# A change to a kernel

A Trainium2 kernel in Tile. Each change is traced through the code before it is run; then its result is given, and at the end why.

## The inputs

From the reference program:

~~~python
D_MODEL = 2048
BATCH = 1
SEQ = 256
DEPTH = 2
N_A = DEPTH // 2
N_B = DEPTH - N_A
EPS = 1e-6
D_FF = 4 * D_MODEL
GLA_HEADS = 4
GLA_DK = (D_MODEL // 2) // GLA_HEADS
GLA_DV = D_MODEL // GLA_HEADS
GLA_GATE_RANK = 16
GLA_GATE_TAU = 16.0
GLA_CHUNK = 64
GLA_QK = GLA_HEADS * GLA_DK
GLA_VV = GLA_HEADS * GLA_DV
GLA_IN = 2 * GLA_QK + 2 * GLA_VV + GLA_GATE_RANK
SWA_HEAD_DIM = 64
SWA_Q_HEADS = D_MODEL // SWA_HEAD_DIM
SWA_KV_HEADS = SWA_Q_HEADS // 8
SWA_GROUP = SWA_Q_HEADS // SWA_KV_HEADS
SWA_WINDOW = 128
SWA_BLOCK = 128
kernel_name = "yoco_gla_swa_sink_hybrid"
_drawn_inputs = setup_inputs
def setup_inputs(seed: int = 0) -> dict:
    key = jax.random.key(seed)
    ks = jax.random.split(key, 20)
    n = jax.random.normal
    f = jnp.float32
    D = D_MODEL
    kvw = SWA_KV_HEADS * SWA_HEAD_DIM
    return {
        "x": n(ks[0], (BATCH, SEQ, D), f),
        "norm_mix": 1.0 + 0.02 * n(ks[1], (DEPTH, D), f),
        "norm_mlp": 1.0 + 0.02 * n(ks[2], (DEPTH, D), f),
        "mlp_w1": n(ks[3], (DEPTH, D, D_FF), f) * D ** -0.5,
        "mlp_w2": n(ks[4], (DEPTH, D_FF, D), f) * D_FF ** -0.5,
        "a_w_in": n(ks[5], (N_A, D, GLA_IN), f) * D ** -0.5,
        "a_w_g2": n(ks[6], (N_A, GLA_GATE_RANK, GLA_QK), f) * GLA_GATE_RANK ** -0.5,
        "a_b_g": 0.1 * n(ks[7], (N_A, GLA_QK), f),
        "a_g_o": 1.0 + 0.02 * n(ks[8], (N_A, GLA_DV), f),
        "a_w_o": n(ks[9], (N_A, GLA_VV, D), f) * GLA_VV ** -0.5,
        "kv_norm": 1.0 + 0.02 * n(ks[10], (D,), f),
        "kv_w_k": n(ks[11], (D, kvw), f) * D ** -0.5,
        "kv_w_v": n(ks[12], (D, kvw), f) * D ** -0.5,
        "kv_g_k": 1.0 + 0.02 * n(ks[13], (SWA_HEAD_DIM,), f),
        "b_w_q": n(ks[14], (N_B, D, SWA_Q_HEADS * SWA_HEAD_DIM), f) * D ** -0.5,
        "b_g_q": 1.0 + 0.02 * n(ks[15], (N_B, SWA_HEAD_DIM), f),
        "b_sinks": 0.5 * n(ks[16], (N_B, SWA_Q_HEADS), f),
        "b_w_o": n(ks[17], (N_B, SWA_Q_HEADS * SWA_HEAD_DIM, D), f) * D ** -0.5,
    }
def setup_inputs(seed=0):
    import zlib
    import numpy as np
    out = dict(_drawn_inputs(seed))
    spreads = {}
    factors = {'a_g_o': 5.132, 'kv_norm': 8.0, 'kv_g_k': 8.0, 'b_g_q': 8.0, 'b_sinks': 34.54}
    for name, (base, spread) in spreads.items():
        noise = np.random.default_rng([zlib.crc32(name.encode()), seed]).standard_normal(out[name].shape)
        drawn = base * np.exp(spread * noise) if base else spread * noise
        out[name] = __import__('jax').numpy.asarray(drawn.astype(out[name].dtype))
    for name, factor in factors.items():
        out[name] = (out[name] * factor).astype(out[name].dtype)
    return out
~~~

## The kernel

This version passes the check below. Parts that the changes do not touch are left out, as marked.

~~~python
from contextlib import ExitStack
import concourse.bass as bass
import concourse.tile as tile
from concourse import mybir
from concourse.masks import make_identity
from concourse._compat import with_exitstack
F32 = mybir.dt.float32
F32R = mybir.dt.float32r
I32 = mybir.dt.int32
AF = mybir.ActivationFunctionType
ALU = mybir.AluOpType
AX = mybir.AxisListType
PSUM = bass.MemoryType.PSUM
P = 128
T = 256
NT = T // P
D = 2048
KT = D // P
C = 512
NC4 = D // C
EPS = 1e-6
H = 4
DK = 256
DV = 512
RANK = 16
TAU = 16.0
GLR0 = 6144
LEVELS = (64, 32, 16, 8, 4, 2, 1)
HD = 64
NEG = -1.0e30
WS = 3
WHL = 4
WPRI = 60
QPRI = 100
LV = 2
WARM = 11
# ... lines 37 to 42 stand in the diff
@with_exitstack
def yoco_kernel(ctx: ExitStack, tc: tile.TileContext, x, norms, mlp_w1, mlp_w2, a_w_in, w_glr, w_gate, a_g_o, a_w_o,
                kv_w_k, kv_w_v, kv_g_k, b_w_q, b_g_q, b_sinks, b_w_o, out):
    nc = tc.nc
    const = ctx.enter_context(tc.tile_pool(name="const", bufs=1))
    xp = ctx.enter_context(tc.tile_pool(name="xp", bufs=NC4))
    actp = ctx.enter_context(tc.tile_pool(name="actp", bufs=8))
    wp = ctx.enter_context(tc.tile_pool(name="wp", bufs=2))
    sm = ctx.enter_context(tc.tile_pool(name="sm", bufs=2))
    ps = {tag: ctx.enter_context(tc.tile_pool(name=f"ps_{tag}", bufs=n, space=PSUM))
          for tag, n in (("tp", 2), ("ms", 2), ("acc", 4))}
    def bank(shape, tag, dtype=F32):
        return ps[tag].tile(shape, dtype, name=tag, tag=tag)
    def small():
        return bank([P, C], "ms")
    due, now = {}, [0]
    def later(n, fn):
        due.setdefault(now[0] + n, []).append(fn)
    def tick():
        now[0] += 1
        for fn in due.pop(now[0], ()):
            fn()
    def mm(o, l, r, start=True, stop=True, **kw):
        nc.tensor.matmul(o, lhsT=l, rhs=r, start=start, stop=stop, **kw)
# ... lines 67 to 73 left out
    with tc.high_priority(offset=WPRI):
        nc.scalar.dma_start(out=gT, in_=norms)
    G_MIX0, G_MIX1, G_MLP0, G_MLP1, G_KV = (gT[:, KT * i:KT * (i + 1)] for i in range(5))
    idle = bank([P, P], "ms")
    for _ in range(WARM):
        mm(idle, ones, ones)
    warm = const.tile([P, 1], F32, name="warm")
    nc.scalar.copy(out=warm, in_=ones[:, 0:1])
    mhalf = const.tile([P, 8], F32, name="mhalf")
    nc.gpsimd.memset(mhalf, -0.5)
    def halve(ws, o=C, n=2, between=None):
        whs = [wp.tile([P, 2, C], F32R, name="wh", tag="wh", bufs=WHL) for _ in range(2)]
        wl = wp.tile([P, 4, C], F32R, name="wl", tag="wl", bufs=WS)
        with tc.high_priority(offset=WPRI):
            for k in range(0, 4, n):
                wh = whs[k // 2]
                js, ks = slice(k % 2, k % 2 + n), slice(k, k + n)
                with ExitStack() as order:
                    if between:
                        for ins in between(k):
                            order.enter_context(tc.issue_after(ins.ins))
                    w = ws[k // 2] if isinstance(ws, list) else ws[:, ks, :o]
                    h = nc.scalar.copy(out=wh[:, js, :o], in_=w)
                    l = nc.vector.tensor_sub(out=wl[:, ks, :o], in0=w, in1=wh.bitcast(F32)[:, js, :o])
                if between:
                    last[:] = h, l
        return [(whs[k // 2][:, k % 2], wl[:, k]) for k in range(4)]
    def split_w(parts, step=4, queue=nc.sync, between=None):
        ws = wp.tile([P, 4, C], F32, name="ws", tag="ws", bufs=WS)
        with tc.high_priority(offset=WPRI):
# ... lines 104 to 112 left out
    def piece(w, col, n=C):
        return lambda kq: [w[kq * C:(kq + 1) * C, col:col + n]]
    def gemm_mov(src, act, evac, step=4):
        accs = []
        def run(kq):
            if kq == 0:
                accs.extend(bank([P, C], "acc") for _ in range(NT))
            halves = split_w(src(kq), step)
            ah, al, _ = act[kq]
            for k in range(4):
                wh, wl = halves[k]
                for t in reversed(range(NT)):
                    tt = slice(t * P, (t + 1) * P)
                    st, sp = kq == 0 and k == 0, kq == 3 and k == 3
                    mm(accs[t], ah[:, k, tt], wh, st, False, skip_group_check=True)
                    mm(accs[t], ah[:, k, tt], wl, False, False, skip_group_check=True)
                    mm(accs[t], al[:, k, tt], wh, False, sp, skip_group_check=True)
                if k == 1:
                    tick()
            tick()
            if kq == 3:
                for t in reversed(range(NT)):
                    evac(t, accs[t])
        return run
    def gemm_sta(src, act, evac, widths=(P, P, P, P), step=4, first=(nc.sync,)):
        nf = len(widths)
        accs = []
        def run(kq):
            if kq == 0:
                accs.extend(bank([P, 2, T], "acc") for _ in range((nf + 1) // 2))
            halves = split_w(src(kq), step, *(() if kq else first))
            ah, al, _ = act[kq]
            for k in range(4):
                wh, wl = halves[k]
                for f in range(nf):
                    st, sp = kq == 0 and k == 0 and f % 2 == 0, kq == 3 and k == 3
                    o = accs[f // 2][:widths[f], f % 2, :]
                    fs = slice(f * P, f * P + widths[f])
                    mm(o, wh[:, fs], ah[:, k], st, False, skip_group_check=True)
                    mm(o, wl[:, fs], ah[:, k], False, False, skip_group_check=True)
                    mm(o, wh[:, fs], al[:, k], False, sp, skip_group_check=True)
                if k == 1:
                    tick()
            tick()
            if kq == 3:
                for b, acc in enumerate(accs):
                    evac(b, acc)
        return run
    wide_tags = [("acc",) * 4, ("tp", "ms", "tp", "ms")]
    def gemm_wide(src, act, evac, last=False):
# ... lines 163 to 165 left out
        def run(kq):
            if kq == 0:
                accs.extend(bank([P, 2, T], tag) for tag in tags)
            halves = split_w(src(kq))
            ah, _, a = act[kq]
            order = [(k, f) for k in range(4) for f in range(4)]
            if kq == 0:
                order = [(k, 2 * h + f) for h in range(2) for k in range(4) for f in range(2)]
            if last and kq == 3:
                order = [(k, f) for f in range(4) for k in range(4)]
            for i, (k, f) in enumerate(order):
                wh, wl = (w[:, f * P:(f + 1) * P] for w in halves[k])
                mm(accs[f].rearrange("p u t -> p (u t)"), wh, a[:, k].rearrange("p u t -> p (u t)"),
                   kq == 0 and k == 0, False, skip_group_check=True)
                mm(accs[f][:, 1], wl, ah[:, k], False, kq == 3 and k == 3, skip_group_check=True)
                if i == 7:
                    tick()
                if last and kq == 3 and k == 3:
                    evac(f, accs[f])
            tick()
            if kq == 3 and not last:
# ... lines 187 to 192 stand in the diff
    def new_act():
        a = actp.tile([P, 4, 2, T], F32R, name="act", tag="act")
        return a[:, :, 0], a[:, :, 1], a
    def scaled(act, kt, src, gcol):
        ah, al, _ = act
        h = nc.scalar.activation(out=ah[:, kt], in_=src, func=AF.Copy, scale=gcol)
        l = nc.vector.scalar_tensor_tensor(out=al[:, kt], in0=src, scalar=gcol, in1=ah.bitcast(F32)[:, kt],
                                           op0=ALU.mult, op1=ALU.subtract)
        return h, l
    def rsqrt(o, v, src, mul, n):
        nc.vector.tensor_scalar(out=v, in0=src, scalar1=mul, scalar2=EPS, op0=ALU.mult, op1=ALU.add)
        nc.gpsimd.tensor_tensor(out=o, in0=v, in1=mhalf[:, :n], op=ALU.pow)
    def along(rb, r):
        pt = small()
        for t in range(NT):
            rw = sm.tile([P, P], F32, name="rw", tag="rw")
            nc.vector.tensor_scalar(out=rw, in0=ones, scalar1=r[:, t:t + 1], scalar2=None, op0=ALU.mult)
            mm(pt[:, t * P:(t + 1) * P], rw, ident)
        nc.scalar.copy(out=rb, in_=pt[:, :T])
    def twice(rb):
        return rb.rearrange("p (o n) -> p o n", o=1).broadcast_to([P, 2, T])
    xt = [xp.tile([P, 4, T], F32, name="xt", tag="xt") for c in range(NC4)]
    act0 = []
    def load_x(c):
        for k in range(0, 4, 2):
            r = c * C + k * P
            with tc.high_priority(offset=WPRI):
                nc.sync.dma_start(out=xt[c][:, k:k + 2], in_=x[r:r + 2 * P].rearrange("(k p) t -> p k t", p=P))
        act0.append(new_act())
        if c:
            for kt in range(4):
                scaled_x(c, kt)
    def scaled_x(c, kt):
        return scaled(act0[c], kt, xt[c][:, kt], G_MIX0[:, c * 4 + kt:c * 4 + kt + 1])
    def scaled_x0(k):
        if k % 2 == 0:
            with ExitStack() as order:
                for ins in last:
                    order.enter_context(tc.issue_after(ins.ins))
                scaled_x(0, k)
                last[:] = scaled_x(0, k + 1)
        return last
    last = []
    rstd = sm.tile([P, NT], F32, name="rstd", tag="rstd")
    rb = sm.tile([P, T], F32, name="rb", tag="rb")
    ga = ExitStack()
    gp = ga.enter_context(tc.tile_pool(name="gp", bufs=1))
    wx0 = gp.tile([P, 2, C], F32, name="wx0")
    ss, rbq = wx0[:, 0].rearrange("p (a t) -> p a t", a=2), wx0[:, 1, :T]
    rb4, rbq4 = (a.rearrange("p (o t n) -> p o t n", o=1, t=NT).broadcast_to([P, 2, NT, P]) for a in (rb, rbq))
    sqx = []
    def square_x(c):
        if c % 2 == 0:
            sqx.append(actp.tile([P, 2, 4, T], F32, name="sqx", tag="act"))
# ... lines 247 to 266 left out
    g2 = ga.enter_context(tc.tile_pool(name="g2", bufs=2))
# ... lines 268 to 285 left out
    wgh = gp.tile([P, 1024], F32R, name="wgh")
# ... lines 287 to 291 left out
        nc.scalar.copy(out=wgh, in_=wg)
        nc.vector.tensor_sub(out=wgl, in0=wg, in1=wgh.bitcast(F32))
    def glr(acc, n):
        ws = wp.tile([P, KT, P], F32, name="ws", tag="ws", bufs=WS)
        nc.sync.dma_start(out=ws, in_=w_glr.rearrange("(k p) n -> p k n", p=P))
        for j in range(2):
            js = slice(8 * j, 8 * j + 8)
            wh = wp.tile([P, 8, P], F32R, name="wh", tag="wh", bufs=WHL)
# ... lines 300 to 338 left out
        nc.scalar.copy(out=two(bT[c2 // 2], c2 % 2), in_=bp)
    def half(a, s, first, width):
        if width:
            o, ot, last = (0, s, [1, s]) if first else (s, -s, [1, s])
        else:
            o, ot, last = s - 1, 1, [0, s]
# ... lines 345 to 347 left out
        m = g2.tile([P, 2, 4 * P], F32, name="mlev", tag="mlev")
# ... lines 349 to 384 left out
        m = g2.tile([P, NT, 4, P], F32, name="mlev", tag="mlev")
# ... lines 386 to 398 left out
    w_in = a_w_in[0]
    def gemm_k(c, step=4, first=(nc.sync,)):
        def evac_k(b, acc):
            def scale():
                nc.vector.tensor_mul(out=two(kTt[c], b), in0=acc.rearrange("p c (t n) -> p c t n", t=NT), in1=rb4)
            later(7 if c == 0 else 1, scale)
        return gemm_sta(piece(w_in, 1024 + c * C), act0, evac_k, step=step, first=first)
    def gemm_q(c):
        def evac_q(b, acc):
            nc.vector.tensor_mul(out=two(qT[c], b), in0=acc.rearrange("p c (t n) -> p c t n", t=NT), in1=rbq4)
        return gemm_sta(piece(w_in, c * C), act0, evac_q)
    def levels(hp, n):
        later(4, lambda: diag(hp))
        for i, s in enumerate(LEVELS):
            later(n + 2 * i, lambda s=s: level(s, hp))
        later(n + 2 * len(LEVELS), lambda: cross(hp))
    run = gemm_k(0, step=1, first=(nc.scalar, scaled_x0))
    for c in range(NC4):
        load_x(c)
        if c == NC4 - 1:
            rstd_x()
        run(c)
    later(3, load_gate)
    glr(bank([P, 2, T], "tp"), 3)
    for hh in range(2):
        for t in range(NT):
            later(6 + 2 * hh + t, lambda t=t, hh=hh: gate(t, hh))
    for c2 in range(4):
        later(CS + c2, lambda c2=c2: cumsum(c2))
    go_all(gemm_q(0))
    levels(0, CS - 6)
    go_all(gemm_k(1))
    go_all(gemm_q(1))
    levels(1, 1)
    vs, gs = {}, {}
    def mix(h, t, act):
        op = bank([P, DV], "ms")
        if t == 0:
            mm(op, AT[:, 0, h], vs[h, 0])
        else:
            mm(op, AT[:, 2, h], vs[h, 0], True, False)
            mm(op, AT[:, 1, h], vs[h, 1], False, True)
        junk = sm.tile([P, C], F32, name="junk", tag="junk", bufs=1)
        ov = sm.tile([P, 2], F32, name="ov", tag="ov")
        nc.scalar.activation(out=junk, in_=op, func=AF.Square, accum_out=ov[:, 0:1])
        rsqrt(ov[:, 1:2], ov[:, 0:1], ov[:, 0:1], 1.0 / DV, 1)
        og = g2.tile([P, DV], F32, name="og", tag="og")
        nc.vector.scalar_tensor_tensor(out=og, in0=op, scalar=ov[:, 1:2], in1=gs[h, t], op0=ALU.mult, op1=ALU.mult)
        oh = g2.tile([P, DV], F32R, name="oh", tag="oh")
        ol = g2.tile([P, DV], F32R, name="ol", tag="ol")
        nc.scalar.copy(out=oh, in_=og)
        nc.gpsimd.tensor_sub(out=ol, in0=og, in1=oh.bitcast(F32))
        def flip():
            tt = slice(0, P) if t == 0 else slice(T - 1, P - 1, -1)
            for src, dst in ((oh, act[0]), (ol, act[1])):
                tp = bank([P, 4, P], "tp", F32R)
                for k in range(4):
# ... lines 456 to 461 stand in the diff
        us = []
        for c in cs:
            if b == 0:
                xh[c] = new_act()
            u = g2.tile([P, 2, T], F32, name="xu", tag="oh")
            for j in range(2):
                kt = 2 * b + j
                nc.vector.scalar_tensor_tensor(out=u[:, j], in0=xt[c][:, kt], scalar=G_MIX0[:, c * 4 + kt:c * 4 + kt + 1],
                                               in1=rb, op0=ALU.mult, op1=ALU.mult)
            ah, al, _ = xh[c]
            nc.scalar.copy(out=ah[:, bs], in_=u)
            nc.vector.tensor_sub(out=al[:, bs], in0=u, in1=ah.bitcast(F32)[:, bs])
            us.append(u)
        if cs[0]:
            return
        if b == 0:
            pair = actp.tile([P, 2, 2, 4, P], F32R, name="cmb", tag="act")
# ... lines 479 to 539 stand in the diff
        for t in range(NT):
            vs[h, t] = g2.tile([P, DV], F32, name="v", tag="v", bufs=4)
            gs[h, t] = g2.tile([P, DV], F32, name="g", tag="g", bufs=4)
        x11, x21, x12, x22 = vs[h, 0], vs[h, 1], gs[h, 0], gs[h, 1]
# ... lines 544 to 582 stand in the diff
            acto[h] = new_act()
        mix(h, t, acto[h])
    for h in range(H):
        def evac_v(t, acc, h=h):
            v = g2.tile([P, DV], F32, name="v", tag="v", bufs=4)
            nc.scalar.activation(out=v, in_=acc, func=AF.Copy, scale=rstd[:, t:t + 1])
            vs[h, t] = v
        def evac_r(t, acc, h=h):
            g = g2.tile([P, DV], F32, name="g", tag="g", bufs=4)
            nc.scalar.activation(out=g, in_=acc, func=AF.Silu, scale=rstd[:, t:t + 1])
            nc.gpsimd.tensor_mul(out=g, in0=g, in1=go)
            gs[h, t] = g
        if h < 2:
            if h == 2 - 1:
                for n, fn in ((6, (0, 0, 1)), (8, (1, 0, 1)), (11, (0, 2)), (12, (1, 2)), (13, (0, 3)), (14, (1, 3))):
                    later(n, lambda fn=fn: normed(*fn))
            go_all(gemm_mov(piece(w_in, 2048 + h * C), act0, evac_v))
            go_all(gemm_mov(piece(w_in, 4096 + h * C), act0, evac_r))
        else:
            seven_vr(h)
        for t in range(NT):
            later(2 + t, lambda h=h, t=t: mix_head(h, t))
    xs = [None] * NC4
    def turn_x(c):
        tps = [bank([P, 4, P], "tp") for _ in range(NT)]
        for t in range(NT):
            src = xt[c][:, :, :P]
            if t:
                src = g2.tile([P, 4, P], F32, name="xr", tag="og")
                nc.scalar.copy(out=src, in_=xt[c][:, :, T - 1:P - 1:-1])
            for k in range(4):
                nc.tensor.transpose(out=tps[t][:, k, :], in_=src[:, k], identity=ident)
        xs[c] = xp.tile([P, NT, C], F32, name="xs", tag="xt")
        for t in range(NT):
            nc.scalar.copy(out=xs[c][:, t], in_=tps[t].rearrange("p k n -> p (k n)"))
    def back(c, b):
        tp = bank([P, 2, NT, P], "tp")
        for j in range(2):
            for t in range(NT):
                nc.tensor.transpose(out=tp[:, j, t], in_=xs[c][:, t, (2 * b + j) * P:(2 * b + j + 1) * P],
                                    identity=ident)
        return tp.rearrange("p j t n -> p j (t n)")
    def operands(acts, gains, c, b):
        tp = back(c, b)
        for a, g in zip(acts, gains):
            if b == 0:
                a[c] = new_act()
            for j in range(2):
                kt = 2 * b + j
                scaled(a[c], kt, tp[:, j], g[:, c * 4 + kt:c * 4 + kt + 1])
    def add_to(c, acts, gains, sq, r):
        def evac(t, acc):
            nc.vector.tensor_add(out=xs[c][:, t], in0=acc, in1=xs[c][:, t])
            if not gains:
                return
            junk = sm.tile([P, C], F32, name="junk", tag="junk", bufs=1)
            nc.scalar.activation(out=junk, in_=xs[c][:, t], func=AF.Square, accum_out=sq[:, t, c:c + 1])
            if t == 0:
                for b in range(2):
                    later(1 + b, lambda b=b: operands(acts, gains, c, b))
                if c == NC4 - 1:
                    later(1, lambda: rstd_of(r, sq))
        return evac
    def new_norm():
        return (sm.tile([P, NT, NC4], F32, name="sq", tag="sq"), sm.tile([P, NT], F32, name="rstd", tag="rstd"))
    def rstd_of(r, sq):
# ... lines 649 to 658 stand in the diff
        for c, kq in ((0, 0), (0, 1), (1, 0), (1, 1), (0, 2), (1, 2)):
            runs[c](kq)
        assert not due
# ... lines 662 to 673 stand in the diff
        mp = mx.enter_context(tc.tile_pool(name="mp", bufs=2))
        rb = sm.tile([P, T], F32, name="rb", tag="rb")
        later(RS + 2, lambda: along(rb, r))
        rb2 = twice(rb)
        sq, nr = new_norm() if gains else (None, None)
        acts = [{} for _ in gains]
        wide_tags.sort()
        vs = [mp.tile([P, C], F32, name=f"v{n}", bufs=1) for n in range(2)]
        def pause():
            pt = small()
            for i in range(2):
                mm(pt[:, i:i + 1], ident, ones[:, 0:1])
        def new_ops():
            pairs = [actp.tile([P, 2, 2, 4, P], F32R, name="ops", tag="act") for _ in range(2)]
            return [t[:, i] for t in pairs for i in range(2)] + \
                [mp.tile([P, 2, 4, P], F32R, name=f"op{i}", bufs=1) for i in range(3)]
        def combine(op, odd, uf):
            ua, ub = (uf[c] for c in sorted(uf)[-2:]) if odd else (uf[max(uf)], None)
            def half(i, a):
                nc.scalar.copy(out=op[i][:, 0], in_=a)
# ... lines 694 to 698 left out
            if not odd:
                half(0, ua[:, :, :P])
                half(6, less(ua[:, :, :P], ua[:, :, P:]))
                return
            e = less(ua[:, :, P:], ub[:, :, P:])
            s = less(ua[:, :, :P], e)
            half(4, e)
            half(2, less(ub[:, :, :P], s))
            half(5, s)
            half(1, ub[:, :, :P])
            half(3, ub[:, :, P:])
        def seven(w, n, op, us, g, final, acts, gains, sq, nr):
            c0, c1 = 2 * n, 2 * n + 1
            x11, x21, x12, x22 = (xs[c][:, t] for c in (c0, c1) for t in range(NT))
            v = vs[n]
            def block(i, j):
                return w[i * C:(i + 1) * C, (c0 + j) * C:(c0 + j + 1) * C]
            def load(pool, tag, bufs, i, j):
                ws = pool.tile([P, 4, C], F32, name=tag, tag=tag, bufs=bufs)
                with tc.high_priority(offset=WPRI):
                    nc.sync.dma_start(out=ws, in_=block(i, j).rearrange("(k p) n -> p k n", p=P))
                return ws
            def more(ws, i, j):
                with tc.high_priority(offset=WPRI):
                    nc.gpsimd.dma_start(out=ws, in_=block(i, j).rearrange("(k p) n -> p k n", p=P), accum_op=ALU.add)
            banks = {}
            def use(b):
                if b in banks:
                    return banks[b], False
                banks[b] = bank([P, C], {"D": "tp", "E": "ms", "F": "ms"}.get(b, "acc"))
                return banks[b], True
            def product(b, o, ws):
                p, st = use(b)
                halves = halve(ws)
                for k in range(4):
                    wh, wl = halves[k]
                    mm(p, op[o][:, 0, k], wh, st and k == 0, False, skip_group_check=True)
                    mm(p, op[o][:, 0, k], wl, False, False, skip_group_check=True)
                    mm(p, op[o][:, 1, k], wh, False, k == 3, skip_group_check=True)
                tick()
                return p
            def plain(i, j, b0, b1, apart=False):
                halves = split_w([block(i, j)])
                ah, al, _ = us[i]
                ps_ = [use(b) for b in (b0, b1)]
                order = [(k, t) for k in range(4) for t in range(NT)]
                for n, (k, t) in enumerate(sorted(order, key=lambda kt: kt[1]) if apart else order):
                    wh, wl = halves[k]
                    p, st = ps_[t]
                    tt = slice(t * P, (t + 1) * P)
                    mm(p, ah[:, k, tt], wh, st and k == 0, False, skip_group_check=True)
                    mm(p, ah[:, k, tt], wl, False, False, skip_group_check=True)
                    mm(p, al[:, k, tt], wh, False, k == 3, skip_group_check=True)
                    if n % 4 == 3:
                        tick()
            add = lambda o, p: nc.vector.tensor_add(out=o, in0=p, in1=o)
            sub = lambda o, p: nc.vector.tensor_sub(out=o, in0=o, in1=p)
# ... lines 756 to 782 left out
            b12 = load(wp, "ws", WS, 0, 1)
# ... lines 784 to 794 left out
            b21 = load(wp, "ws", WS, 1, 0)
# ... lines 796 to 803 left out
        for g in range(4):
            w = w2[g * D:(g + 1) * D]
            seven_of = 0 if g == 3 and not gains else 2
            us, op, uf = {}, None, {}
            later(1 if g else RS + 5, pause)
            for c in range(NC4):
# ... lines 810 to 814 left out
                def evac_u(f, acc, c=c, ms=ms):
# ... lines 816 to 824 left out
                    bs = slice(f - 1, f + 1)
                    nc.vector.scalar_tensor_tensor(out=m, in0=m, scalar=0.0, in1=rb2, op0=ALU.max, op1=ALU.mult)
                    nc.scalar.activation(out=uf[c][:, bs], in_=m, func=AF.Square)
                    if c >= seven_of:
                        ah, al, _ = us[c]
# ... lines 830 to 855 left out
        nc.scalar.copy(out=xt[c][:, 2 * b:2 * b + 2], in_=back(c, b))
    (actk, actq), rstd = mlp(mlp_w1[0], mlp_w2[0], actm, rm, (G_KV, G_MIX1))
    sa = ExitStack()
    sp = sa.enter_context(tc.tile_pool(name="sp", bufs=1))
    s2 = sa.enter_context(tc.tile_pool(name="s2", bufs=2))
# ... lines 861 to 888 left out
    def head_norm(acc, n, t):
        sq = s2.tile([P, n, HD], F32, name="hsq", tag="hsq")
# ... lines 891 to 895 left out
    def flip(src, n, dst):
        for i in range(0, n, 4):
            tp = bank([P, 4, P], "tp", F32R)
# ... lines 899 to 912 left out
        nc.scalar.copy(out=khl[:, 0], in_=kn2)
# ... lines 914 to 917 left out
    acta = [None] * 4
# ... lines 919 to 928 left out
            q = s2.tile([P, 8, P], F32R, name="qTt", tag="qTt")
# ... lines 930 to 947 left out
    def softmax(g, t, sc):
        f = qTs[g, t][1]
        st = s2.tile([P, 4, 8], F32, name="st", tag="st")
        nmx, es, su, rd = (st[:, i] for i in range(4))
        nc.vector.tensor_reduce(out=nmx, in_=sc, axis=AX.X, op=ALU.max)
# ... lines 953 to 955 left out
        nc.gpsimd.tensor_sub(out=es, in0=nmx, in1=nsink[:, 8 * g:8 * g + 8])
        for h in range(8):
            nc.scalar.activation(out=sc[:, h], in_=sc[:, h], func=AF.Exp, bias=nmx[:, h:h + 1], scale=f[:, h:h + 1],
                                 accum_out=su[:, h:h + 1])
        nc.scalar.activation(out=es, in_=es, func=AF.Exp)
        nc.vector.tensor_add(out=rd, in0=su, in1=es)
        nc.vector.reciprocal(out=rd, in_=rd)
        nc.vector.tensor_mul(out=sc, in0=sc, in1=st[:, 3].rearrange("p (b o) -> p b o", o=1).broadcast_to([P, 8, P]))
    def masked(t, sc):
        scp = sc.rearrange("p (a f) n -> p f a n", f=2)
        pos = []
        for f in range(2):
            tp = bank([P, 4, P], "tp")
            for p in range(4):
                nc.tensor.transpose(out=tp[:, p, :], in_=scp[:, f, p], identity=ident)
            po = s2.tile([P, 4, P], F32, name="po", tag="po")
            if t == 0:
                nc.scalar.copy(out=po, in_=tp)
                pos.append(((po, 0),))
            else:
                pv = s2.tile([P, 4, P], F32, name="pv", tag="pv")
                for o, m in ((po, ownT), (pv, prevT)):
                    nc.vector.tensor_mul(out=o, in0=tp, in1=rows(m, 4))
                pos.append(((po, 1), (pv, 0)))
        return pos
    def weighted(g, t, pos):
        if acta[g] is None:
            acta[g] = new_act()
        ah, al, _ = acta[g]
        ops = bank([P, 4, P], "ms")
        for f in range(2):
            for i, (p, w) in enumerate(pos[f]):
                mm(ops[f * HD:(f + 1) * HD], vv[:, w, g], p, i == 0, i == t)
        tt = slice(t * P, (t + 1) * P)
        nc.scalar.copy(out=ah[:, :, tt], in_=ops)
        nc.vector.tensor_sub(out=al[:, :, tt], in0=ops, in1=ah.bitcast(F32)[:, :, tt])
    def attend(g):
        sc, pos = {}, {}
        def a(t):
            sc[t] = s2.tile([P, 8, P], F32, name="sc", tag="sc")
            scores(g, t, sc[t])
            softmax(g, t, sc[t])
        def b(t):
            pos[t] = masked(t, sc[t])
        for t in range(NT):
            sa_, sb_, sc_ = (x[t] for x in (ATT if g < 3 else ATT_LAST))
            later(sa_, lambda t=t: a(t))
            later(sb_, lambda t=t: b(t))
            later(sc_, lambda t=t: weighted(g, t, pos[t]))
# ... lines 1005 to 1011 stand in the diff
        "b_w_q", "b_g_q", "b_sinks", "b_w_o"]
_OUTS = [((D, T), "float32")]
def _layout(inputs):
    import numpy as _np
    r = {k: _np.asarray(v) for k, v in inputs.items()}
    x = r["x"][0]
    r["x"] = _np.concatenate([x[:P], x[:P - 1:-1]]).T
    norms = _np.concatenate([r["norm_mix"], r["norm_mlp"], r["kv_norm"][None]])
    r["norms"] = norms.reshape(5 * KT, P).T
    r["w_glr"], r["w_gate"] = _np.zeros((D, P), x.dtype), _np.zeros((P, H * DK), x.dtype)
    for i in range(3):
        r["w_glr"][:, 32 * i:32 * i + RANK] = r["a_w_in"][0][:, GLR0:]
        r["w_gate"][32 * i:32 * i + RANK] = r["a_w_g2"][0]
    r["w_gate"][96] = r["a_b_g"][0]
    return {n: _np.ascontiguousarray(r[n]) for n in _INS}
def kernel(**inputs):
# ... lines 1028 to 1034 left out
    for name, a in _layout(inputs).items():
        arrays[f"in_{name}_dram"] = a
        args.append(nc.dram_tensor(f"in_{name}_dram", a.shape, _mybir.dt.from_np(a.dtype), kind="ExternalInput").ap())
    for i, (shape, dtype) in enumerate(_OUTS):
        dt = _mybir.dt.from_np(_np.dtype(dtype))
        args.append(nc.dram_tensor(f"out_{i}_dram", shape, dt, kind="ExternalOutput").ap())
# ... lines 1041 to 1043 left out
    return _np.ascontiguousarray(r.results[0]["out_0_dram"].T)[None]
~~~

## The check

Each version is built for the chip and then run in the instruction-level simulator with its race detector on. The run must end, and the outputs must be finite and agree with the reference within bounds. A version can fail by a data race, a semaphore race, a deadlock, NaN or inf, wrong values, a read of memory that it has not written, or a refusal by the build. The simulator fills memory that was never written with NaN and refuses most reads of bytes that still belong to an earlier tile. Tile gives a tile its slot at its first write; tiles of one tag take their slots in the order in which the code first writes them, while other ready work may be reordered; a deadlock over slots is found when the kernel is built. The race detector takes semaphore waits and drains, with what follows from them, as order. Queue order serves between TensorE's matmuls and transposes, except in the row-tile case below; on another engine it does not order a compute instruction's write after an earlier compute instruction's read, whatever the distance. It also counts as data races, when nothing orders them, two engines on one PSUM bank and 32-partition quadrant, reads included; two matmuls from different row tiles of one tiling mode into one bank and quadrant; and two Pool instructions in which different Q7 cores both read or both write the same 16 partitions, the cores being counted from each operand's start partition. A wait on an engine's compute instruction covers its earlier compute instructions. Most reads of SBUF or PSUM bytes last written under another tensor's name are refused, padding included.

## Change 1, to the kernel above

~~~diff
--- before.py
+++ after.py
@@ -37,6 +37,7 @@
 CS = 13
 RS = 4
 MX = 2
+COMB = (1, 3)
 SQ = (3, 2)
 ATT = (5, 3), (10, 8), (11, 10)
 ATT_LAST = (5, 3), (10, 8), (11, 10)
@@ -187,6 +188,82 @@
                 for f in range(4):
                     evac(f, accs[f])
         return run
+    class Seven:
+        def __init__(self, block, act, es, wx):
+            self.at, self.act, self.wx, self.banks = block, act, wx, {}
+            self.e5, self.s2, self.s4, self.e7 = ([o[:, 0], o[:, 1]] for o in es)
+        def block(self, i, j):
+            return self.at(i, j).rearrange("(k p) n -> p k n", p=P)
+        def use(self, b):
+            if b in self.banks:
+                return self.banks[b], False
+            self.banks[b] = bank([P, C], "tp" if b == "D" else "acc")
+            return self.banks[b], True
+        def load(self, i, j):
+            ws = wp.tile([P, 4, C], F32, name="ws", tag="ws", bufs=WS)
+            with tc.high_priority(offset=WPRI):
+                nc.sync.dma_start(out=ws, in_=self.block(i, j))
+            return ws
+        def load_x(self, i, j, more=True):
+            with tc.high_priority(offset=WPRI):
+                for n in range(2):
+                    o, a = self.wx[n], self.block(i, j)[:, 2 * n:2 * n + 2]
+                    if more:
+                        nc.gpsimd.dma_start(out=o, in_=a, accum_op=ALU.add)
+                    else:
+                        nc.sync.dma_start(out=o, in_=a)
+        def token(self, c, t):
+            return [a[:, :, t * P:(t + 1) * P] for a in self.act[c][:2]]
+        def product(self, b, o, ws):
+            p, st = self.use(b)
+            halves = halve(ws)
+            for k in range(4):
+                wh, wl = halves[k]
+                mm(p, o[0][:, k], wh, st and k == 0, False, skip_group_check=True)
+                mm(p, o[0][:, k], wl, False, False, skip_group_check=True)
+                mm(p, o[1][:, k], wh, False, k == 3, skip_group_check=True)
+            tick()
+            return p
+        def plain(self, i, j, b0, b1):
+            halves = halve(self.load(i, j))
+            ps_ = [self.use(b) for b in (b0, b1)]
+            for k in range(4):
+                wh, wl = halves[k]
+                for t in range(NT):
+                    p, st = ps_[t]
+                    a, l = self.token(i, t)
+                    mm(p, a[:, k], wh, st and k == 0, False, skip_group_check=True)
+                    mm(p, a[:, k], wl, False, False, skip_group_check=True)
+                    mm(p, l[:, k], wh, False, k == 3, skip_group_check=True)
+                if k % 2:
+                    tick()
+        def run(self, after):
+            self.load_x(0, 0, False)
+            p = self.product("A", self.token(0, 0), self.wx)
+            self.load_x(0, 1)
+            after["p1"](p)
+            self.plain(2, 1, "E", "F")
+            y = self.load(1, 1)
+            self.product("E", self.s4, y)
+            b12 = self.load(0, 1)
+            with tc.high_priority(offset=WPRI):
+                nc.vector.tensor_add(out=b12, in0=b12, in1=y)
+            after["p7"](self.product("C", self.e7, b12))
+            self.plain(3, 1, "E", "F")
+            after["ef"](self.banks["E"], self.banks["F"])
+            p = self.product("D", self.e5, self.wx)
+            self.load_x(1, 1)
+            after["p5"](p)
+            self.plain(2, 0, "A", "C")
+            self.plain(3, 0, "A", "C")
+            after["p56"](self.product("D", self.s2, self.wx))
+            b21 = self.load(1, 0)
+            with tc.high_priority(offset=WPRI):
+                for n in range(2):
+                    nc.vector.tensor_add(out=self.wx[n], in0=self.wx[n], in1=b21[:, 2 * n:2 * n + 2])
+            self.product("A", self.token(1, 0), b21)
+            after["a"](self.banks["A"])
+            after["c"](self.product("C", self.token(1, 1), self.wx))
     def go_all(run):
         for kq in range(4):
             run(kq)
@@ -456,6 +533,16 @@
                     nc.tensor.transpose(out=tp[:, k, :], in_=src[:, k * P:(k + 1) * P], identity=identr)
                 nc.scalar.copy(out=dst[:, :, tt], in_=tp.bitcast(F32))
         later(MX, flip)
+    def combinations(os, bs, us, es, sf):
+        ua, ub = us
+        sub = lambda o, i, j: nc.vector.tensor_sub(out=o, in0=i, in1=j)
+        sub(es[:, 0], ua[:, :, P:], ub[:, :, P:])
+        sub(es[:, 1], ua[:, :, :P], es[:, 0])
+        sub(sf[:, 0], ub[:, :, :P], es[:, 1])
+        sub(sf[:, 1], ua[:, :, :P], ua[:, :, P:])
+        for o, e in zip(os, (es[:, 0], es[:, 1], sf[:, 0], sf[:, 1])):
+            nc.scalar.copy(out=o[:, 0, bs], in_=e)
+            sub(o[:, 1, bs], e, o.bitcast(F32)[:, 0, bs])
     xh, comb = {}, {}
     def normed(b, *cs):
         bs = slice(2 * b, 2 * b + 2)
@@ -479,61 +566,10 @@
             comb["es"] = [pair[:, i] for i in range(2)] + \
                 [g2.tile([P, 2, 4, P], F32R, name="cmb1", tag="mlev"),
                  wgh.rearrange("p (a k n) -> p a k n", a=2, k=4)]
-        ua, ub = us
-        es, sf = (g2.tile([P, 2, 2, P], F32, name="xe", tag="ol") for _ in range(2))
-        sub = lambda o, i, j: nc.vector.tensor_sub(out=o, in0=i, in1=j)
-        sub(es[:, 0], ua[:, :, P:], ub[:, :, P:])
-        sub(es[:, 1], ua[:, :, :P], es[:, 0])
-        sub(sf[:, 0], ub[:, :, :P], es[:, 1])
-        sub(sf[:, 1], ua[:, :, :P], ua[:, :, P:])
-        for o, e in zip(comb["es"], (es[:, 0], es[:, 1], sf[:, 0], sf[:, 1])):
-            nc.scalar.copy(out=o[:, 0, bs], in_=e)
-            sub(o[:, 1, bs], e, o.bitcast(F32)[:, 0, bs])
+        combinations(comb["es"], bs, us, *(g2.tile([P, 2, 2, P], F32, name="xe", tag="ol") for _ in range(2)))
     def seven_vr(h):
-        banks = {}
-        def use(b):
-            if b in banks:
-                return banks[b], False
-            banks[b] = bank([P, C], "tp" if b == "D" else "acc")
-            return banks[b], True
-        def block(i, j):
-            c = (2048, 4096)[j] + h * C
-            return w_in[i * C:(i + 1) * C, c:c + C].rearrange("(k p) n -> p k n", p=P)
-        def load(i, j):
-            ws = wp.tile([P, 4, C], F32, name="ws", tag="ws", bufs=WS)
-            with tc.high_priority(offset=WPRI):
-                nc.sync.dma_start(out=ws, in_=block(i, j))
-            return ws
-        def load_x(i, j, queue=nc.gpsimd, **kw):
-            with tc.high_priority(offset=WPRI):
-                for n in range(2):
-                    queue.dma_start(out=wx[n], in_=block(i, j)[:, 2 * n:2 * n + 2], **kw)
-        def token(c, t):
-            return [a[:, :, t * P:(t + 1) * P] for a in xh[c][:2]]
-        e5, s2, s4, e7 = ([o[:, 0], o[:, 1]] for o in comb["es"])
-        def product(b, o, ws):
-            p, st = use(b)
-            halves = halve(ws)
-            for k in range(4):
-                wh, wl = halves[k]
-                mm(p, o[0][:, k], wh, st and k == 0, False, skip_group_check=True)
-                mm(p, o[0][:, k], wl, False, False, skip_group_check=True)
-                mm(p, o[1][:, k], wh, False, k == 3, skip_group_check=True)
-            tick()
-            return p
-        def plain(i, j, b0, b1):
-            halves = halve(load(i, j))
-            ps_ = [use(b) for b in (b0, b1)]
-            for k in range(4):
-                wh, wl = halves[k]
-                for t in range(NT):
-                    p, st = ps_[t]
-                    a, l = token(i, t)
-                    mm(p, a[:, k], wh, st and k == 0, False, skip_group_check=True)
-                    mm(p, a[:, k], wl, False, False, skip_group_check=True)
-                    mm(p, l[:, k], wh, False, k == 3, skip_group_check=True)
-                if k % 2:
-                    tick()
+        wx = [wx0, g2.tile([P, 2, C], F32, name="wx1", tag="mlev")]
+        z = Seven(lambda i, j: w_in[i * C:(i + 1) * C, (2048, 4096)[j] + h * C:][:, :C], xh, comb["es"], wx)
         add = lambda o, i, j: nc.vector.tensor_add(out=o, in0=i, in1=j)
         sub = lambda o, i, j: nc.vector.tensor_sub(out=o, in0=i, in1=j)
         v = g2.tile([P, C], F32, name="vp", tag="vp", bufs=1)
@@ -544,39 +580,18 @@
         def silu(g):
             nc.scalar.activation(out=g, in_=g, func=AF.Silu)
             nc.gpsimd.tensor_mul(out=g, in0=g, in1=go)
-        wx = [wx0, g2.tile([P, 2, C], F32, name="wx1", tag="mlev")]
-        load_x(0, 0, nc.sync)
-        p = product("A", token(0, 0), wx)
-        load_x(0, 1, accum_op=ALU.add)
-        nc.scalar.mul(out=v, in_=p, mul=-1.0)
-        plain(2, 1, "E", "F")
-        y = load(1, 1)
-        product("E", s4, y)
-        b12 = load(0, 1)
-        with tc.high_priority(offset=WPRI):
-            nc.vector.tensor_add(out=b12, in0=b12, in1=y)
-        p = product("C", e7, b12)
-        nc.scalar.copy(out=x22, in_=p)
-        plain(3, 1, "E", "F")
-        p = product("D", e5, wx)
-        load_x(1, 1, accum_op=ALU.add)
-        nc.scalar.copy(out=x21, in_=p)
-        plain(2, 0, "A", "C")
-        plain(3, 0, "A", "C")
-        add(v, product("D", s2, wx), v)
-        add(x12, banks["E"], v)
-        silu(x12)
-        sub(x22, v, x22)
-        add(x22, banks["F"], x22)
-        silu(x22)
-        sub(x21, x21, v)
-        b21 = load(1, 0)
-        with tc.high_priority(offset=WPRI):
-            for n in range(2):
-                nc.vector.tensor_add(out=wx[n], in0=wx[n], in1=b21[:, 2 * n:2 * n + 2])
-        product("A", token(1, 0), b21)
-        nc.scalar.copy(out=x11, in_=banks["A"])
-        add(x21, product("C", token(1, 1), wx), x21)
+        ef = []
+        def p56(p):
+            add(v, p, v)
+            add(x12, ef[0], v)
+            silu(x12)
+            sub(x22, v, x22)
+            add(x22, ef[1], x22)
+            silu(x22)
+            sub(x21, x21, v)
+        z.run({"p1": lambda p: nc.scalar.mul(out=v, in_=p, mul=-1.0), "p7": lambda p: nc.scalar.copy(out=x22, in_=p),
+               "ef": lambda e, f: ef.extend((e, f)), "p5": lambda p: nc.scalar.copy(out=x21, in_=p), "p56": p56,
+               "a": lambda p: nc.scalar.copy(out=x11, in_=p), "c": lambda p: add(x21, p, x21)})
     acto = [None] * H
     def mix_head(h, t):
         if t == 0:
@@ -649,10 +664,11 @@
         v = sm.tile([P, 2, NT], F32, name="rv", tag="rv")
         nc.vector.tensor_reduce(out=v[:, 0], in_=sq, axis=AX.X, op=ALU.add)
         rsqrt(r, v[:, 1], v[:, 0], 1.0 / D, NT)
-    def residual(w, act, gains, first=False):
+    def residual(w, act, gains, first=False, room=None):
         sq, r = new_norm()
         acts = [{} for _ in gains]
-        runs = [gemm_mov(piece(w, c * C), act, add_to(c, acts, gains, sq, r)) for c in range(NC4)]
+        evacs = [add_to(c, acts, gains, sq, r) for c in range(NC4)]
+        runs = [gemm_mov(piece(w, c * C), act, evacs[c]) for c in range(NC4)]
         if first:
             for c in range(2):
                 later(1 + 2 * c, lambda c=c: turn_x(c))
@@ -662,12 +678,51 @@
         if first:
             for c in (2, 3):
                 later(c, lambda c=c: turn_x(c))
+        es = []
+        if room:
+            for b in range(2):
+                later(COMB[b], lambda b=b: combine_act(es, act, b, room))
         for c, kq in ((0, 3), (1, 3)):
             runs[c](kq)
-        for c in (2, 3):
-            go_all(runs[c])
+        if not room:
+            for c in (2, 3):
+                go_all(runs[c])
+            return acts, r
+        v, wx = room["v"](), room["wx"]()
+        x11, x21, x12, x22 = (xs[c][:, t] for c in (2, 3) for t in range(NT))
+        add = lambda o, p: nc.vector.tensor_add(out=o, in0=p, in1=o)
+        sub = lambda o, p: nc.vector.tensor_sub(out=o, in0=o, in1=p)
+        def p56(p):
+            add(v, p)
+            evacs[3](1, v)
+            evacs[3](0, v)
+            sub(x21, v)
+        def last(p):
+            evacs[2](1, p)
+            evacs[2](0, zs.banks["A"])
+        zs = Seven(lambda i, j: w[i * C:(i + 1) * C, (2 + j) * C:(3 + j) * C], act, es, wx)
+        zs.run({"p1": lambda p: nc.scalar.mul(out=v, in_=p, mul=-1.0), "p7": lambda p: sub(x22, p),
+                "ef": lambda e, f: (add(x12, e), add(x22, f)), "p5": lambda p: add(x21, p), "p56": p56,
+                "a": lambda p: None, "c": last})
         return acts, r
-    (actm,), rm = residual(a_w_o[0], acto, (G_MLP0,), True)
+    def combine_act(es, act, b, room):
+        bs = slice(2 * b, 2 * b + 2)
+        if not es:
+            pair = actp.tile([P, 2, 2, 4, P], F32R, name="cmb", tag="act")
+            es.extend([pair[:, i] for i in range(2)] + room["es"]())
+        us = []
+        for c in range(2):
+            u = room["u"]()
+            nc.vector.tensor_add(out=u, in0=act[c][0].bitcast(F32)[:, bs], in1=act[c][1].bitcast(F32)[:, bs])
+            us.append(u)
+        combinations(es, bs, us, *(room["e"]() for _ in range(2)))
+    (actm,), rm = residual(a_w_o[0], acto, (G_MLP0,), True, {
+        "v": lambda: g2.tile([P, C], F32, name="vp", tag="vp", bufs=1),
+        "wx": lambda: [wx0, g2.tile([P, 2, C], F32, name="wx1", tag="mlev")],
+        "es": lambda: [g2.tile([P, 2, 4, P], F32R, name="cmb1", tag="mlev"),
+                       wgh.rearrange("p (a k n) -> p a k n", a=2, k=4)],
+        "u": lambda: g2.tile([P, 2, T], F32, name="xu", tag="oh"),
+        "e": lambda: g2.tile([P, 2, 2, P], F32, name="xe", tag="ol")})
     ga.close()
     def mlp(w1, w2, act, r, gains):
         mx = ExitStack()
@@ -1005,7 +1060,12 @@
     for g in range(4):
         go_all(gemm_mov(piece(b_w_q[0], g * C), actq, evac_q2(g)))
         attend(g)
-    (actm,), rm = residual(b_w_o[0], acta, (G_MLP1,))
+    (actm,), rm = residual(b_w_o[0], acta, (G_MLP1,), False, {
+        "v": lambda: s2.tile([P, C], F32, name="vp", tag="hsq"),
+        "wx": lambda: [s2.tile([P, 2, C], F32, name="wx", tag="sc") for _ in range(2)],
+        "es": lambda: [s2.tile([P, 2, 4, P], F32R, name="cmb1", tag="qTt") for _ in range(2)],
+        "u": lambda: s2.tile([P, 2, T], F32, name="xu", tag="po"),
+        "e": lambda: s2.tile([P, 2, 2, P], F32, name="xe", tag="pv")})
     sa.close()
     mlp(mlp_w1[1], mlp_w2[1], actm, rm, ())
 _INS = ["x", "norms", "mlp_w1", "mlp_w2", "a_w_in", "w_glr", "w_gate", "a_g_o", "a_w_o", "kv_w_k", "kv_w_v", "kv_g_k",
~~~

### Trace

1. The hunks in order.
 - `COMB = (1, 3)`: two tick offsets.
 - `class Seven`: the seven-product scheme moved out of `seven_vr`. It uses tag `ws`, banks A, C, E, F in `acc` and D in `tp`, and callbacks in `after`.
 - `combinations`: the operand differences moved out of `normed`, with scratch tiles passed in.
 - `normed` calls it with two `xe` tiles of tag `ol`.
 - `seven_vr` builds a `Seven` with `wx0` and a `mlev` tile; the evacuations become callbacks.
 - `residual` gains `room`. Columns c = 2, 3 go through `Seven`, evacuated by `evacs[2]` and `evacs[3]`; `combine_act` makes operands from `act[0]` and `act[1]`.
 - Both residual calls pass room: tags `vp`, `mlev`, `oh`, `ol` and `wgh` in the first; `hsq`, `sc`, `qTt`, `po`, `pv` in the second.

2. Does the refactored `seven_vr` keep its arithmetic? `run` issues load (0,0), p1 in A, accumulate (0,1), plain(2,1), E with s4, C with e7, plain(3,1), D with e5, accumulate (1,1), plains (2,0) and (3,0), D with s2, then A and C. That is the removed order. `ef` stores banks E and F, and `p56` reads them after D, as the old lines did. `self.wx` is a list, so `halve` takes `ws[k // 2]`. The column slice `[..., col + h*C:][:, :C]` is 512 wide. It holds.

3. Is the residual algebra right? With j = 0, 1 standing for c = 2, 3, `x11, x21, x12, x22` are xs[2] t0, xs[2] t1, xs[3] t0, xs[3] t1.
 - v = -p1 + (p5+p6).
 - x22 = x - p7 + F + v and x12 = x + E + v.
 - x21 = x + p5 - v + C and x11 = x + A.
 These are the signs of `seven_vr` with the residual added in place. C is read for p7 in mid-group and then added to; the Trainium skill's PSUM page allows a synchronised read of a partial sum in mid-group. The values would be right.

4. Are `xs[2]`, `xs[3]` and the operands made in time? After `assert not due`, `turn_x(2)` is due at +2, `turn_x(3)` at +3, and `combine_act` at +1 and +3. The two runs with kq = 3 give two ticks each, four in all. All four calls therefore precede the `x11...` line, and `es` holds four entries before `Seven` is built.

5. Do the slots suffice? In `act`, 8 slots: four of `acto`, one `cmb`, then new acts for c = 0 and c = 1, seven in all; c = 3 makes eight. The ninth, c = 2, comes after the last products, whose matmuls free the old ones without needing it. In `mlev`, 2 slots: `cmb1` is written at +1, once the old `cmb1` and `wx1` are finished, and the new `wx1` takes the other. `oh` and `ol` each hold two live tiles of 2 KiB. In the second call `qTt` and `sc` each hold two tiles of 1024 fp32 per partition, the size of `q` and `sc`; `po`, `pv` and `hsq` get 512. No cycle appears.

6. Are the new operands legal? `u` is a VectorE add of two SBUF views at partition 0, bitcast to F32, shape [P, 2, T]. The callbacks read one PSUM operand each (`add(x12, e)`, `sub(x22, p)`), and `evacs[3](1, v)` reads two SBUF tensors starting in one quadrant. The Trainium skill's PSUM page allows a VectorE instruction at most one PSUM input, which these keep. The accumulating DMA is issued from gpsimd, the only queue that the skill's DMA page allows for it. All legal.

7. Who writes what the norm reads? `evac` in `add_to` writes `accum_out=sq[:, t, c:c + 1]`, one column per c. It also holds `if c == NC4 - 1: later(1, lambda: rstd_of(r, sq))`, under `if t == 0`. Hence c = 3 is treated as the last column. Before the change, `for c in (2, 3): go_all(runs[c])` evacuated c = 2 first. Does `Seven` keep that order?

8. The trip by hand, in the first residual. Columns 0 and 1 of `sq` are written after `runs[0](3)` and `runs[1](3)`. In `run`, `after["p56"]` calls `evacs[3](1, v)`, writing sq[:, 1, 3], then `evacs[3](0, v)`, writing sq[:, 0, 3] and registering `operands` at now + 1 and now + 2 and `rstd_of` at now + 1. Next comes `self.product("A", self.token(1, 0), b21)`, whose end calls `tick()`. That tick fires `rstd_of`. Only after the following product, C, does `after["c"]` call `last`, which runs `evacs[2](1, p)` and `evacs[2](0, ...)`, the sole writers of sq[:, :, 2].

9. Does a line close this? `rstd_of` does `tensor_reduce(out=v[:, 0], in_=sq, axis=AX.X, op=ALU.add)` over all four columns at both t. Tile tracks dependencies on writes already traced; the write of column 2 is traced later, so it becomes a write after this read. `sq` is a fresh `sm` tile from `new_norm()`, with no memset among the printed lines. The printed lines show no earlier user of tag `sq`, so the bytes of column 2 hold the simulator's NaN fill; had an earlier tile owned the slot, the read would be refused. Nothing closes it. In the code this sum goes through `rsqrt` to `r`, and on to `along` in the MLP.

10. The second residual repeats it: same `Seven.run`, same `evacs` order, another `sq`. It is reached later.

11. Weighing: slots, operands and algebra stand. The certain fault on every schedule is the reduction of `sq` in the first residual, one product before column 2 has been written. It is a read of never-written memory, whose visible sign may be NaN; the cause ranks first. The forecast is that the run stops on this read.

Verdict before the run: it reads memory that it has not written, or goes out of bounds (chance of passing: 4 in 100).

### Result

The version read memory that it had not written, or went out of bounds.

~~~text
RuntimeError: Attempt to read data for sbuf tensor sq_2914 (id: 348) accessed memory that's partially uninitialized
~~~

## Trying a fix

Steps 7 to 9 found this: `sq_2914` is the first residual's `sq`. `rstd_of`, queued by `evacs[3]`, reduces it at the tick inside product A, while column 2 is still unwritten. The reduction must be queued by whichever column `residual` evacuates last.

~~~diff
--- before.py
+++ after.py
@@ -646,5 +646,5 @@
                 kt = 2 * b + j
                 scaled(a[c], kt, tp[:, j], g[:, c * 4 + kt:c * 4 + kt + 1])
-    def add_to(c, acts, gains, sq, r):
+    def add_to(c, acts, gains, sq, r, final=NC4 - 1):
         def evac(t, acc):
             nc.vector.tensor_add(out=xs[c][:, t], in0=acc, in1=xs[c][:, t])
@@ -656,5 +656,5 @@
                 for b in range(2):
                     later(1 + b, lambda b=b: operands(acts, gains, c, b))
-                if c == NC4 - 1:
+                if c == final:
                     later(1, lambda: rstd_of(r, sq))
         return evac
@@ -668,5 +668,5 @@
         sq, r = new_norm()
         acts = [{} for _ in gains]
-        evacs = [add_to(c, acts, gains, sq, r) for c in range(NC4)]
+        evacs = [add_to(c, acts, gains, sq, r, 2 if room else NC4 - 1) for c in range(NC4)]
         runs = [gemm_mov(piece(w, c * C), act, evacs[c]) for c in range(NC4)]
         if first:
~~~

Both residuals now queue `rstd_of` from `evacs[2](0, ...)`, after all eight entries of `sq` are traced. It fires at the first MLP tick, before `along` at RS + 2, and the c = 2 operands follow at ticks 1 and 2, before kq = 2 needs them. The act count stays eight until then. The remaining risk is a later fault, in slots of the second residual or in values, that the early stop hid. Chance of passing: 85 in 100.

The patched version passed the check.

The run confirms that the reduction was queued too early, and it bears the forecast out; the patched version was not run on a chip. The patch cures the fault: `rstd_of` is queued after the last writer of `sq`, and the seven products keep their order. It gives up nothing of the change. Both residual calls share the lines mended, so no other printed place needs it, though no run tested the second call alone.

## Why change 1 failed

Tile orders a read behind the writes already issued when the read is issued, and a write issued later only has to wait for that read. The rule rests on the code's issue order and on the dependency tracking that step 9 uses. Before the change, `for c in (2, 3): go_all(runs[c])` protected these lines, since it made c = 3 the last column evacuated. A chip would be harmed too: the code sums stale bytes into the norm.

The trace in hindsight. The forecast was right, and by the real cause. Steps 7 to 9 decided it. The message settles step 9's doubt whether the bytes count as unwritten or as an earlier tile's.

Step 5's slot counts stand, and the passing run shows that no slot cycle arises: the `act` tile for c = 2 is still the ninth in the patched version. Step 10 holds as well, since both calls go through the same `evacs` order, but the failing run stopped before it could show the second.

To carry over. When a change reorders the writes that fill a tile, check every trigger that stands for "all parts written", such as `if c == NC4 - 1`, and see that the read it queues is issued after the last writer.
